# A change to a kernel

A Trainium2 kernel in raw Bass. Each change is traced through the code before it is run; then its result is given, and at the end why.

## The inputs

From the reference program:

~~~python
D_MODEL = 2048
BATCH = 1
SEQ = 1024
DEPTH = 1
DEC_BATCH = 8
DEC_SEQ = 16
PAST_LEN = 1024
CHUNK = 64
WINDOW = 128
WIN_CHUNKS = WINDOW // CHUNK
ATT_WIDTH = D_MODEL // 2
GLA_WIDTH = D_MODEL - ATT_WIDTH
HEAD_DIM = 64
N_HEADS = ATT_WIDTH // HEAD_DIM
N_KV = 4
GQA_REP = N_HEADS // N_KV
N_GLA = 4
GLA_DV = GLA_WIDTH // N_GLA
GLA_DK = GLA_DV // 2
GLA_KW = N_GLA * GLA_DK
GATE_RANK = 16
GATE_TAU = 16.0
EPS = 1e-6
ATT_SCALE = HEAD_DIM ** -0.5
ATT_CACHE = min(WINDOW, PAST_LEN)
IN_SIZES = (ATT_WIDTH, N_KV * HEAD_DIM, N_KV * HEAD_DIM, ATT_WIDTH,
            GLA_KW, GLA_KW, GLA_WIDTH, GLA_WIDTH, GATE_RANK)
IN_TOTAL = sum(IN_SIZES)
SPLITS = tuple(int(s) for s in np.cumsum(IN_SIZES)[:-1])
kernel_name = "hymba_swa_sink_gla_streaming_step"
_drawn_inputs = setup_inputs
def setup_inputs(seed: int = 0) -> dict:
    key = jax.random.key(seed)
    ks = jax.random.split(key, 16)
    f32 = jnp.float32
    nrm = jax.random.normal
    return {
        "x_prompt": nrm(ks[0], (BATCH, SEQ, D_MODEL), f32),
        "x_sample": nrm(ks[1], (DEC_BATCH, DEC_SEQ, D_MODEL), f32),
        "cache_k": nrm(ks[2], (DEPTH, DEC_BATCH, ATT_CACHE, N_KV, HEAD_DIM), f32),
        "cache_v": nrm(ks[3], (DEPTH, DEC_BATCH, ATT_CACHE, N_KV, HEAD_DIM), f32),
        "state_gla": nrm(ks[4], (DEPTH, DEC_BATCH, N_GLA, GLA_DK, GLA_DV), f32) * 0.5,
        "norm_g": 1.0 + 0.02 * nrm(ks[5], (DEPTH, D_MODEL), f32),
        "w_in": nrm(ks[6], (DEPTH, D_MODEL, IN_TOTAL), f32) * D_MODEL ** -0.5,
        "w_gate_up": nrm(ks[7], (DEPTH, GATE_RANK, GLA_KW), f32) * GATE_RANK ** -0.5,
        "b_gate": 0.1 * nrm(ks[8], (DEPTH, GLA_KW), f32),
        "q_norm_g": 1.0 + 0.02 * nrm(ks[9], (DEPTH, HEAD_DIM), f32),
        "k_norm_g": 1.0 + 0.02 * nrm(ks[10], (DEPTH, HEAD_DIM), f32),
        "sinks": 0.5 * nrm(ks[11], (DEPTH, N_HEADS), f32),
        "gla_norm_g": 1.0 + 0.02 * nrm(ks[12], (DEPTH, GLA_DV), f32),
        "w_out": nrm(ks[13], (DEPTH, ATT_WIDTH + GLA_WIDTH, D_MODEL), f32) * (ATT_WIDTH + GLA_WIDTH) ** -0.5,
    }
def setup_inputs(seed=0):
    import zlib
    import numpy as np
    out = dict(_drawn_inputs(seed))
    spreads = {}
    factors = {'q_norm_g': 64.0, 'sinks': 64.0, 'gla_norm_g': 23.926}
    for name, (base, spread) in spreads.items():
        noise = np.random.default_rng([zlib.crc32(name.encode()), seed]).standard_normal(out[name].shape)
        drawn = base * np.exp(spread * noise) if base else spread * noise
        out[name] = __import__('jax').numpy.asarray(drawn.astype(out[name].dtype))
    for name, factor in factors.items():
        out[name] = (out[name] * factor).astype(out[name].dtype)
    return out
~~~

## The kernel

This version passes the check below. Parts that the changes do not touch are left out, as marked.

~~~python
from contextlib import ExitStack
import concourse.bass as bass
from concourse import mybir
P = 128
D_MODEL = 2048
SEQ = 1024
DEC_BATCH = 8
DEC_SEQ = 16
CACHE = 128
HEAD_DIM = 64
N_HEADS = 16
N_KV = 4
GQA = N_HEADS // N_KV
N_GLA = 4
# ... lines 15 to 17 left out
TAU = 16.0
# ... lines 19 to 22 left out
NTP = SEQ // P
# ... lines 24 to 42 left out
LEVELS = (64, 32, 16, 8, 4, 2, 1)
DEC_LEVELS = (8, 4, 2, 1)
# ... lines 45 to 54 left out
M_DIAG = len(LEVELS) * 256
M_SCAN = M_DIAG + 4 * P
M_SCAN_DEC = M_SCAN + 4 * P
M_ALL = M_SCAN_DEC + 4 * P
MASKED = -1.0e30
def project(nc, sem, dram):
    (x_p, x_s, cache_k, cache_v, state, norm_g, w_in, w_up, b_gate, qg, kg, sinks, gla_g, consts, tables,
     win_kp, win_vp, gla_p, win_ks, win_vs, gla_s, h_t, o_t, w_out, y_p, y_s) = dram
    with ExitStack() as ctx:
# ... lines 64 to 71 left out
        work = sb("work", [P, 9216])
        sq_parts = sb("sq_parts", [P, 2 * TN + P], F32R)
        consts_sb = sb("consts_sb", [P, C_MASK0])
        tables_sb = sb("tables_sb", [P, M_ALL], U8)
        w_up_sb = sb("w_up_sb", [LRR + 1, N_GLA * DK])
# ... lines 77 to 97 left out
        banks = [ctx.enter_context(nc.psum_tensor(f"p1_{i}", [P, 512], F32)) for i in range(8)]
# ... lines 99 to 101 left out
        ub = banks[3:8]
# ... lines 103 to 169 left out
        sb_pt = sem("sb_pt")
        sb_s = sem("sb_s")
        sb_w = sem("sb_w")
        sb_xc = sem("sb_xc")
        sb_xt = sem("sb_xt")
        sd_ds = sem("sd_ds")
        sd_gp = sem("sd_gp")
        sd_in = [sem(f"sd_in{i}") for i in range(2)]
        sd_k = sem("sd_k")
        sd_out = [sem(f"sd_out{i}") for i in range(2)]
        sd_q = sem("sd_q")
        sd_up = sem("sd_up")
        sl_a = sem("sl_a")
        sl_b = sem("sl_b")
# ... lines 184 to 190 stand in the diff
        sl_gt = sem("sl_gt")
        sl_ini = sem("sl_ini")
        sl_k = sem("sl_k")
        sl_kt = sem("sl_kt")
        sl_ktok = sem("sl_ktok")
        sl_la = sem("sl_la")
        sl_log = sem("sl_log")
        sl_lr = sem("sl_lr")
        sl_o = sem("sl_o")
        sl_og = sem("sl_og")
        sl_on = sem("sl_on")
        sl_p = sem("sl_p")
        sl_q = sem("sl_q")
        sl_rs = sem("sl_rs")
# ... lines 205 to 210 left out
        sl_vtr = sem("sl_vtr")
        sl_zz = sem("sl_zz")
# ... lines 213 to 247 left out
        def w_raw(j, k, n):
            buf = first_raw if type(j) is int and j == 0 else raw
# ... lines 250 to 253 left out
        def _(sp):
# ... lines 255 to 265 left out
            for half in range(2):
                rows = slice(half * HEAD_DIM, half * HEAD_DIM + HEAD_DIM)
# ... lines 268 to 277 left out
            for half in range(2):
                for gp in range(2):
                    for r in range(GQA):
                        rows = slice(half * HEAD_DIM + r * DEC_SEQ, half * HEAD_DIM + r * DEC_SEQ + DEC_SEQ)
# ... lines 282 to 284 left out
            def load_w(j, col, n):
                for q in range(4):
                    if type(j) is int and j == 1:
# ... lines 288 to 291 left out
            def out_loads():
# ... lines 293 to 304 left out
                def load_pieces(first, last):
                    for p, (q, n, i) in list(enumerate(pieces()))[first:last]:
# ... lines 307 to 316 left out
                for half in range(2):
                    sp.wait_ge(sd_out[half], 16 * N_GLA)
# ... lines 319 to 332 left out
                for g in range(NGRP):
                    for k in range(4 if g == 0 else 0, KT):
# ... lines 335 to 341 left out
                        if piece_after(g, k) is not None:
# ... lines 343 to 347 left out
            def store_item(j, row, n_rows, gates=None):
                for n in range(NG):
# ... lines 350 to 352 left out
                    if gates is None:
# ... lines 354 to 419 left out
        bank_s, bank_t, bank_o = ub[0:2], ub[2:4], ub[4]
        def attend_pe(pe, t, later=0):
            def values():
                pe.wait_ge(sa_v, 16 * t + 16)
                for kt in range(2):
                    for c in range(2):
                        mm = pe.transpose(bank_t[0][:, kt * 256 + c * P:kt * 256 + c * P + P],
                                          a_v[:, c, kt * P:kt * P + P], ident)
                mm.then_inc(sa_vtr, 1)
            def scores(g):
# ... lines 430 to 432 left out
                for half in range(2):
                    rows = slice(half * HEAD_DIM, half * HEAD_DIM + HEAD_DIM)
# ... lines 435 to 438 left out
            def turn(g):
# ... lines 440 to 446 left out
            def outputs(pair):
                pe.wait_ge(sa_pt, 8 * t + (4 * pair + 5))
                pe.wait_ge(sa_out, 2 * t + (pair + 1))
                for kt in range(2):
                    for half in range(2):
                        g = 2 * pair + half
# ... lines 453 to 456 left out
            def at(*stages):
                return lambda: [f(*a) for f, *a in stages]
            stages = {1: at((values,), (scores, 0)), 7: at((scores, 1)), 15: at((turn, 0)), 17: at((scores, 2)),
                      19: at((turn, 1)), 24: at((outputs, 0)), 26: at((scores, 3)), 28: at((turn, 2)),
                      41: at((turn, 3)), 46: at((outputs, 1))}
            return {step + later * (46 - step) // 45: stage for step, stage in stages.items()}
        class attend_act:
            def __init__(self, act):
                self.act = act
            def load(self, t):
                act = self.act
                if type(t) is int and t == 1:
# ... lines 469 to 487 left out
            def exps(self, t, g):
# ... lines 489 to 491 left out
                act.activation(a_es[i], a_sk[i], ACT.Exp).then_inc(sa_e, 1)
                for r in range(GQA):
                    act.activation(a_p[i][:, r, :], a_p[i][:, r, :], ACT.Exp, bias=a_neg[i][:, r:r + 1],
                                   accum_out=a_sum[i][:, r:r + 1]).then_inc(sa_e, 1)
            def copy_probs(self, t, g):
                act = self.act
                if not (type(t) is int and 2 * t + g // 2 == 0):
                    act.wait_ge(sa_o, 2 * t + g // 2)
                for kt in range(2):
                    act.wait_ge(sa_t, 8 * t + (2 * g + kt + 1))
                    act.activation(a_pt[g % 2][:, kt, :], bank_t[kt][:, :], ACT.Copy).then_inc(sa_pt, 1)
            def copy_out(self, t, pair):
                act = self.act
                act.wait_ge(sa_o, 2 * t + (pair + 1))
                act.wait_ge(sa_st, 64 * t + 32 * pair + 16)
                act.activation(a_o, bank_o[:, :], ACT.Copy).then_inc(sa_out, 1)
                act.wait_ge(sa_out, 2 * t + (pair + 2))
                for half in range(2):
                    row = (2 * pair + half) * 256
# ... lines 511 to 513 left out
            def tile(self, t):
                def part_0():
                    self.act.wait_ge(sa_vtr, t + 1)
                    self.act.activation(a_vtok, bank_t[0][:, :].rearrange("p (k n) -> p k n", k=2), ACT.Copy)\
# ... lines 518 to 522 left out
                def part_1():
# ... lines 524 to 527 left out
                    if not (type(t) is int and t == NTP - 1):
# ... lines 529 to 533 left out
        class attend_dve:
# ... lines 535 to 540 left out
            def shift(self, t, g):
# ... lines 542 to 544 left out
                if not (type(t) is int and 4 * t + g < 2):
                    dve.wait_ge(sa_t, 8 * t + (2 * g - 2))
                for r in (0, 2, 1, 3):
                    h = GQA * g + r
                    if r < 2:
                        dve.wait_ge(sa_s, 8 * t + (2 * g + r + 1))
                        dve.nop(nofuse=True)
                    dve.tensor_tensor_reduce(
                        out=a_p[i][:, r, :], in0=bank_s[r % 2][:, (r // 2) * 256:(r // 2) * 256 + 256],
                        in1=a_mask[:, 0, :], scale=1.0, scalar=sink_row[:, h:h + 1], op0=ALU.add, op1=ALU.max,
                        accum_out=a_mx[i][:, r:r + 1]).then_inc(sa_max, 1)
                dve.wait_ge(sa_max, 16 * t + (4 * g + 5))
                dve.tensor_scalar(a_neg[i], a_mx[i], -1.0, None, ALU.mult).then_inc(sa_dv, 1)
                dve.wait_ge(sa_dv, 4 * t + (g + 1))
                dve.tensor_tensor(a_sk[i], sink_row[:, GQA * g:GQA * g + GQA], a_neg[i], ALU.add).then_inc(sa_neg, 1)
            def divide(self, t, g):
# ... lines 561 to 567 left out
                for r in range(GQA):
                    dve.tensor_scalar(a_p[i][:, r, :], a_p[i][:, r, :], a_den[i][:, r:r + 1], None, ALU.mult)\
# ... lines 570 to 581 left out
                    self.dve.tensor_copy(a_mask[:, 0, :], a_mask[:, 1, :]).then_inc(sa_mk, 1)
                    self.divide(t, 3)
                return part_0, part_1, part_2
        def four(x):
            return x.rearrange("p (h n) -> p h n", h=N_GLA)
        l_q, l_k = work[:, 0:512], work[:, 512:1024]
        l_v = work[:, 1024:2048]
        l_vtok = work[:, 2048:3072]
        l_b = work[:, 3072:3584]
        l_e = [work[:, 3584:4096], work[:, 4096:4608]]
        l_z = [work[:, 4608:5120], work[:, 5120:5632]]
        l_att = work[:, 5632:6144]
        l_qe = work[:, 6144:6656]
        l_ktok = work[:, 6656:7168]
# ... lines 596 to 606 stand in the diff
                pe.wait_ge(sl_lr, 16 * t + 16)
                pe.wait_ge(sl_up, 4 * t + 1)
                for h in range(N_GLA):
                    mm = pe.matmul(ub[0][:, h * P:h * P + P], w_up_sb[:, h * P:h * P + P], lr[:, :],
                                   start=True, stop=True)
                mm.then_inc(sl_log, 1)
            def values():
                pe.wait_ge(sl_v, 16 * t + 16)
                pe.wait_ge(sl_on, 4 * t + 1)
                for c in range(8):
# ... lines 617 to 636 stand in the diff
                if i == 1:
# ... lines 638 to 643 stand in the diff
                                   start=True, stop=True)
                mm.then_inc(sl_p, 1)
            def outputs():
                pe.wait_ge(sl_cp, len(LEVELS) * t + len(levels))
                pe.wait_ge(sl_dcp, t + 1)
                pe.wait_ge(sl_vtok, 2 * t + 2)
                for h in range(N_GLA):
                    hs = slice(h * P, h * P + P)
                    out = ub[1 + h // 2][:, (h % 2) * DV:(h % 2) * DV + DV]
                    pe.matmul(out, l_att[:, hs], l_vtok[:, h * DV:h * DV + DV], start=True, stop=False)
                    mm = pe.matmul(out, l_qe[:, hs], l_s[:, h * DV:h * DV + DV], start=False, stop=True)
                    if h % 2:
                        mm.then_inc(sl_o, 1)
                pe.wait_ge(sl_ktok, t + 1)
                for h in range(N_GLA):
                    hs = slice(h * P, h * P + P)
                    mm = pe.matmul(ub[4 * (h // 2)][:, (h % 2) * DV:(h % 2) * DV + DV], l_ktok[:, hs],
                                   l_vtok[:, h * DV:h * DV + DV], start=True, stop=True)
                    if h % 2:
                        mm.then_inc(sl_ds, 1)
            def turn(decoded=False):
                if not decoded:
                    pe.wait_ge(sl_up, 4 * t + 5)
                for c in range(8):
                    if c % 2 == 0:
                        pe.wait_ge(sl_on, 4 * t + (c // 2 + 2))
# ... lines 670 to 679 stand in the diff
                stages[step] = lambda i=i: level(i)
            return stages
        class linear_act:
            def __init__(self, act):
                self.act = act
            def load_lr(self, t):
                self.act.dma_start(lr[0:LRR, :], h_t[LR0:LR0 + LRR, ds(t * P + PAD, P)]).then_inc(sl_lr, 16)
            def load(self, t):
                act = self.act
                cols = ds(t * P + PAD, P)
                act.dma_start(four(l_q), h_t[GQ0:GK0, cols].rearrange("(c p) n -> p c n", p=P)).then_inc(sl_q, 16)
                act.dma_start(four(l_k), h_t[GK0:GV0, cols].rearrange("(c p) n -> p c n", p=P)).then_inc(sl_k, 16)
            def load_v(self, t):
                act = self.act
                if type(t) is int and t == 0:
# ... lines 695 to 697 left out
                act.dma_start(l_v.rearrange("p (c n) -> p c n", c=8),
# ... lines 699 to 707 left out
                act.sem_inc(sl_og, 1)
            def exp(self, t, i, out, in_, scale):
                self.act.activation(out, in_, ACT.Exp, scale=scale / TAU).then_inc(sl_ex, 1)
            def gates(self, t):
                act = self.act
                act.preload_act_table_set("natural_log_exp_and_others")
                act.wait_ge(sl_log, t + 1)
                act.activation(l_e[0], ub[0][:, :], ACT.Abs).then_inc(sl_a, 1)
                act.wait_ge(sl_a, 3 * t + 1)
                act.activation(l_e[0], l_e[0], ACT.Exp, scale=-1.0).then_inc(sl_a, 1)
                act.wait_ge(sl_a, 3 * t + 2)
                act.activation(l_e[0], l_e[0], ACT.Ln, bias=1.0).then_inc(sl_a, 1)
            def values(self, t):
                act = self.act
# ... lines 722 to 727 stand in the diff
                self.exp(t, 0, l_e[0], l_b, 1.0)
                n = DEC_SEQ if dec else P
                act.activation(l_eb[:, 0:4 * P // n], l_b.rearrange("p (m n) -> p m n", n=n)[:, :, n - 1],
                               ACT.Exp, scale=1.0 / TAU).then_inc(sl_eb, 1)
                act.wait_ge(sl_d, (NZ - 1) * t + 1)
                self.exp(t, 1, l_e[1], l_e[1], -1.0)
            def keys(self, t):
                self.act.wait_ge(sl_kt, t + 1)
                self.act.activation(l_ktok, ub[3][:, :], ACT.Copy).then_inc(sl_ktok, 1)
# ... lines 737 to 743 stand in the diff
                for h in range(N_GLA):
                    act.wait_ge(sl_o, 2 * t + (h // 2 + 1))
                    act.activation(l_o[:, h * DV:h * DV + DV], ub[1 + h // 2][:, (h % 2) * DV:(h % 2) * DV + DV],
                                   ACT.Square, accum_out=l_ss[:, h:h + 1]).then_inc(sl_sq, 1)
            def leave(self, t):
                act = self.act
                act.wait_ge(sl_st, 16 * t + 16)
                og = l_og.rearrange("p (h e n) -> p h e n", e=2, n=P)
                for i in range(2):
                    act.wait_ge(sl_gt, 2 * t + (i + 1))
                    bank = ub[3 + i][:, :].rearrange("p (h e n) -> p h e n", e=2, n=P)
                    for e in range(2):
                        act.activation(og[:, 2 * i:2 * i + 2, e, :], bank[:, :, e, :], ACT.Copy,
                                       scale=gn_col[:, e:e + 1]).then_inc(sl_og, 1)
                act.wait_ge(sl_og, 4 * t + 5)
                act.dma_start(o_t[D_MODEL // 2:D_MODEL, ds(t * P, P)].rearrange("(c p) n -> p c n", p=P),
                              l_og.rearrange("p (c n) -> p c n", c=8)).then_inc(sl_st, 16)
            def tile(self, t):
                def part_0():
                    self.gates(t)
                    self.load_lr(t + 1)
                    if not (type(t) is int and t == 0):
                        self.leave(t - 1)
                    self.load_v(t)
                    self.decays(t)
                    self.level(t, 0, LEVELS[0])
                    self.keys(t)
                    for i in range(1, 4):
                        self.level(t, i, LEVELS[i])
                def part_1():
                    self.values(t)
# ... lines 775 to 781 stand in the diff
        class linear_dve:
            def __init__(self, dve):
                self.dve = dve
            def first(self):
                dve = self.dve
                dve.wait_ge(sb_w, 16 * 5)
                dve.memset(l_s, 0.0).then_inc(sl_ini, 1)
                dve.memset(l_att, 0.0).then_inc(sl_ini, 1)
                dve.memset(lr[:, :], 1.0).then_inc(sl_ini, 1)
# ... lines 791 to 801 stand in the diff
                dve.scalar_tensor_tensor(out=l_e[1], in0=ub[0][:, :], scalar=0.0, in1=l_e[0], op0=ALU.min,
                                         op1=ALU.subtract).then_inc(sl_la, 1)
                dve.wait_ge(sl_la, t + 1)
# ... lines 805 to 811 stand in the diff
                dve.wait_ge(sl_ex, NZ * t + 2)
                dve.wait_ge(sl_k, 16 * t + 16)
                dve.tensor_tensor(l_z[0], l_k, l_e[1], ALU.mult).then_inc(sl_zz, 1)
            def level(self, t, i, s):
                dve = self.dve
                dve.wait_ge(sl_ex, NZ * t + (i + 3))
                if i == 1:
# ... lines 819 to 836 stand in the diff
            def variance(self, t):
                dve = self.dve
                dve.wait_ge(sl_sq, 4 * t + 4)
                dve.tensor_scalar(l_var, l_ss, 1.0 / DV, EPS, ALU.mult, ALU.add).then_inc(sl_var, 1)
            def scale_out(self, t):
                dve = self.dve
                dve.wait_ge(sl_rs, t + 1)
                for h in range(N_GLA):
                    dve.tensor_scalar(l_o[:, h * DV:h * DV + DV],
                                      ub[1 + h // 2][:, (h % 2) * DV:(h % 2) * DV + DV],
                                      l_rstd[:, h:h + 1], None, ALU.mult).then_inc(sl_on, 1)
            def state(self, t):
                dve = self.dve
                dve.wait_ge(sl_eb, t + 1)
                for h in range(N_GLA):
                    dve.wait_ge(sl_ds, 2 * t + (h // 2 + 1))
                    sh = l_s[:, h * DV:h * DV + DV]
                    dve.scalar_tensor_tensor(out=sh, in0=sh, scalar=l_eb[:, h:h + 1],
                                             in1=ub[4 * (h // 2)][:, (h % 2) * DV:(h % 2) * DV + DV],
                                             op0=ALU.mult, op1=ALU.add).then_inc(sl_up, 1)
            def tile(self, t):
                def part_0():
                    self.gates(t)
                    self.level(t, 0, LEVELS[0])
                    for i in range(1, 4):
                        self.level(t, i, LEVELS[i])
                        self.take(t, i - 1, LEVELS[i - 1])
                def part_1():
                    for i in range(4, 7):
                        self.level(t, i, LEVELS[i])
                        self.take(t, i - 1, LEVELS[i - 1])
                def part_2():
                    self.take(t, 6, LEVELS[6])
# ... lines 870 to 873 left out
        def linear_pool(pool, t, levels, n):
            pool.wait_ge(sl_b, t + 1)
            for i, (n, at) in enumerate([(n, n - 1)] + [(2 * s, s - 1) for s in levels]):
                if i:
                    pool.wait_ge(sl_zz, NZ * t + i)
                b = l_b.rearrange("p (m n) -> p m n", n=n)
                pool.tensor_tensor(l_e[(i + 1) % 2].rearrange("p (m n) -> p m n", n=n), b,
                                   b[:, :, at:at + 1].to_broadcast([P, 4 * P // n, n]), ALU.subtract)\
                    .then_inc(sl_d, 1)
        def linear_rstd(pool, t):
            pool.wait_ge(sl_var, t + 1)
            pool.tensor_tensor(l_rstd, l_var, mhalf[:, 0:1].to_broadcast([P, N_GLA]), ALU.pow).then_inc(sl_rs, 1)
        T = NTP
        HALF = DEC_BATCH // 2
        d_s = [work[:, 0:1024], work[:, 4608:5632]]
        d_q = work[:, 3584:4608]
        d_q_own = work[:, 3584:4736].rearrange("p (s m) -> p s m", m=P + DEC_SEQ)[:, :, 0:DEC_SEQ]
        d_k = l_v
        d_bank = ub[3:5]
        class decode_pe:
# ... lines 894 to 901 stand in the diff
            def half(self, h, half):
                pe = self.pe
                out = ub[1 + h // 2][:, (h % 2) * DV:(h % 2) * DV + DV]
                vh = l_vtok[:, h * DV:h * DV + DV]
                if half == 0:
                    pe.wait_ge(sl_cp, len(LEVELS) * T + len(DEC_LEVELS))
                    pe.wait_ge(sl_dcp, T + 1)
                    pe.wait_ge(sl_vtok, 2 * T + 2)
                    pe.wait_ge(sd_q, h + 2)
                    pe.matmul(out, l_att[:, h * P:h * P + P], vh, start=True, stop=False)
                pe.wait_ge(sd_in[half], 16 * (h + 1))
                for i in range(HALF):
                    s = half * HALF + i
                    mm = pe.matmul(out, d_q[:, s * P:s * P + P], d_s[half][:, i * DV:i * DV + DV],
# ... lines 916 to 927 left out
            def out(self):
                def turn():
                    self.pe.wait_ge(sd_up, DEC_BATCH * N_GLA)
                    linear_stages(self.pe, T)[-1](decoded=True)
                return {24: turn}
        class decode_act:
            def __init__(self, act, lin):
                self.act, self.lin = act, lin
# ... lines 936 to 938 left out
                    .then_inc(sd_in[half], 16)
            def store(self, h, half):
                self.act.wait_ge(sd_up, DEC_BATCH * h + HALF * half + HALF)
                self.act.dma_start(gla_s[half * HALF:half * HALF + HALF, h].rearrange("s d e -> d s e"),
                                   d_s[half].rearrange("p (s e) -> p s e", s=HALF)).then_inc(sd_out[half], 16)
            def levels(self):
                act, lin = self.act, self.lin
                def part_0():
                    lin.gates(T)
                    lin.leave(T - 1)
                    lin.load_v(T)
                    act.wait_ge(sl_up, 4 * NTP + 1)
                    act.dma_start(gla_p.rearrange("h d e -> d h e"), l_s.rearrange("p (h e) -> p h e", h=N_GLA))\
                       .then_inc(sd_gp, 16)
# ... lines 953 to 962 stand in the diff
                    self.load(0, 1)
                return part_0, part_1, lambda: None
            def head(self, h):
                def part_0():
                    if h:
                        self.act.wait_ge(sd_out[1], 16 * h)
                        self.load(h, 1)
                def part_2():
                    self.store(h, 1)
                    if h + 1 < N_GLA:
                        self.act.wait_ge(sd_out[0], 16 * (h + 1))
                        self.load(h + 1, 0)
                return part_0, lambda: self.store(h, 0), part_2
            def out(self):
                def part_0():
                    act = self.act
                    act.wait_ge(sd_ds, 4 * N_GLA)
                    for h in range(N_GLA):
                        act.activation(l_o[:, h * DV:h * DV + DV],
                                       ub[1 + h // 2][:, (h % 2) * DV:(h % 2) * DV + DV],
                                       ACT.Square, accum_out=l_ss[:, h:h + 1]).then_inc(sl_sq, 1)
                return part_0, lambda: self.lin.leave(T), lambda: None
            def end(self):
                for half in range(2):
                    self.act.wait_ge(sd_out[half], 16 * N_GLA)
                self.act.wait_ge(sd_gp, 16)
                self.act.wait_ge(sl_st, 16 * (NT + 1))
        class decode_dve:
            def __init__(self, dve, lin):
                self.dve, self.lin = dve, lin
            def levels(self):
                dve, lin = self.dve, self.lin
                def part_0():
                    dve.wait_ge(sl_o, 2 * NTP)
                    dve.memset(l_att, 0.0).then_inc(sl_ini, 1)
                    dve.wait_ge(sl_ini, 4)
                    lin.gates(T, dec=True)
                    lin.level(T, 0, DEC_LEVELS[0])
                    for i in range(1, len(DEC_LEVELS)):
                        lin.level(T, i, DEC_LEVELS[i])
                        lin.take(T, i - 1, DEC_LEVELS[i - 1])
                def part_1():
                    lin.take(T, len(DEC_LEVELS) - 1, DEC_LEVELS[-1])
                    dve.memset(d_q, 0.0).then_inc(sd_q, 1)
                return part_0, part_1, lambda: None
            def head(self, h):
                dve = self.dve
                def part_0():
                    if h:
                        dve.wait_ge(sd_ds, 4 * h)
                    else:
                        dve.wait_ge(sd_q, 1)
                        dve.wait_ge(sl_ktok, T + 1)
                        dve.wait_ge(sl_vtok, 2 * T + 2)
                        dve.wait_ge(sl_eb, T + 1)
                    dve.tensor_copy(d_q_own, l_qe[:, h * P:h * P + P].rearrange("p (s n) -> p s n", n=DEC_SEQ))\
                       .then_inc(sd_q, 1)
                    for s in range(DEC_BATCH):
                        ins = dve.tensor_scalar(d_k[:, s * P:s * P + P], l_ktok[:, h * P:h * P + P],
                                                seq_col[:, s:s + 1], None, ALU.mult)
                    ins.then_inc(sd_k, 1)
                return part_0, lambda: self.update(h, 0), lambda: self.update(h, 1)
            def update(self, h, half):
                dve = self.dve
                for i in range(HALF):
# ... lines 1028 to 1030 left out
                    dve.scalar_tensor_tensor(out=sh, in0=sh, scalar=l_eb[:, m:m + 1],
                                             in1=d_bank[i // 2][:, (i % 2) * DV:(i % 2) * DV + DV],
                                             op0=ALU.mult, op1=ALU.add).then_inc(sd_up, 1)
            def out(self):
                def part_0():
                    self.lin.variance(T)
                    self.lin.scale_out(T)
# ... lines 1038 to 1056 left out
        kb, vb, sb_, pb, nb = ub
        ob = sb_
        def cached_pe(pe, b, first=False):
            def exports():
                pe.wait_ge(sb_in, 16 * 8)
                pe.wait_ge(sa_out, 2 * NTP + 1)
                for i, x in enumerate((b_kp, b_vp, b_kn, b_vn)):
                    for c in range(2):
                        mm = pe.transpose(ub[i][:, c * P:c * P + P], x[:, c, :], ident)
                    mm.then_inc(sb_xt, 1)
            def keys():
# ... lines 1068 to 1074 left out
            def scores():
                pe.wait_ge(sb_ks, b + 1)
                pe.nop(nofuse=True)
                for gp in range(2):
                    for half in range(2):
                        rows = slice(half * HEAD_DIM, half * HEAD_DIM + HEAD_DIM)
# ... lines 1081 to 1083 left out
            def turn():
# ... lines 1085 to 1091 left out
            def outputs():
                pe.wait_ge(sb_cv, 16 * b + 16)
                pe.wait_ge(sb_pc, 2 * b + 2)
                for g in range(N_KV):
                    cols = slice((g // 2) * P + (g % 2) * HEAD_DIM, (g // 2) * P + (g % 2) * HEAD_DIM + HEAD_DIM)
                    dims = slice(g * HEAD_DIM, g * HEAD_DIM + HEAD_DIM)
# ... lines 1098 to 1100 left out
            def first_keys():
                exports()
                pe.wait_ge(sb_xc, 4)
                keys()
            return {12: first_keys if first else keys, 20: scores, 32: turn, 42: outputs}
        class cached_act:
# ... lines 1107 to 1111 left out
            def first(self):
# ... lines 1113 to 1126 left out
                for i in range(4):
                    act.wait_ge(sb_xt, i + 1)
                    act.activation(b_ex[i], ub[i][:, 0:256], ACT.Copy).then_inc(sb_xc, 1)
# ... lines 1130 to 1134 left out
            def sequence(self, b):
                act = self.act
                more = not (type(b) is int and b == DEC_BATCH - 1)
                def part_0():
                    act.wait_ge(sb_kt, b + 1)
                    act.activation(b_ks[:, :, 0:CACHE], kb[:, 0:256].rearrange("p (g n) -> p g n", g=2), ACT.Copy)
                    act.activation(b_vnew, vb[0:DEC_SEQ, 0:256], ACT.Copy).then_inc(sb_ks, 1)
# ... lines 1142 to 1144 left out
                    act.activation(b_es, b_sk, ACT.Exp)
                    for gp in range(2):
                        act.activation(b_p[:, gp, :], sb_[:, gp * KEYS:gp * KEYS + KEYS], ACT.Exp,
                                       bias=b_neg[:, gp:gp + 1], accum_out=b_sum[:, gp:gp + 1]).then_inc(sb_e, 1)
                    act.wait_ge(sb_pt, 2 * b + 1)
                    act.activation(b_ptc, pb[:, 0:256], ACT.Copy).then_inc(sb_pc, 1)
                    act.wait_ge(sb_pt, 2 * b + 2)
                    act.activation(b_ptn, nb[0:DEC_SEQ, 0:256], ACT.Copy).then_inc(sb_pc, 1)
                    act.wait_ge(sb_av, b + 2)
                    act.activation(b_o[:, :, ds(b * DEC_SEQ, DEC_SEQ)],
                                   ob[0:HEAD_DIM, 0:256].rearrange("p (h n) -> p h n", h=N_HEADS), ACT.Copy)\
# ... lines 1156 to 1159 left out
            def last(self):
                self.act.wait_ge(sb_oc, DEC_BATCH)
                self.act.dma_start(o_t[0:D_MODEL // 2, SEQ:TOK].rearrange("(h d) n -> d h n", d=HEAD_DIM), b_o)\
                    .then_inc(sb_w, 16)
                self.act.wait_ge(sb_w, 16 * 5)
        class cached_dve:
# ... lines 1166 to 1170 left out
            def sequence(self, b):
                dve = self.dve
                def part_0():
# ... lines 1174 to 1184 left out
                    dve.tensor_scalar(b_neg, b_mn, -1.0, None, ALU.mult).then_inc(sb_dv, 1)
                    dve.wait_ge(sb_dv, 5 * b + 3)
                    dve.tensor_tensor(b_sk, sink_dec[:, :], b_neg, ALU.add).then_inc(sb_neg, 1)
                def part_1():
# ... lines 1189 to 1193 left out
                    for gp in range(2):
                        dve.tensor_scalar(b_p[:, gp, :], b_p[:, gp, :], b_den[:, gp:gp + 1], None, ALU.mult)\
# ... lines 1196 to 1198 left out
        def _(pool):
# ... lines 1200 to 1209 left out
            pool.tensor_copy(tables_sb[:, :], work[:, 2 * D_MODEL:2 * D_MODEL + M_ALL]).then_inc(s_tables, 1)
# ... lines 1211 to 1215 left out
            with pool.Fori(J_GLA, J_LEV) as j:
                linear_pool(pool, j - J_GLA, LEVELS, P)
                split(pool, j + 1)
                linear_rstd(pool, j - J_GLA)
            linear_pool(pool, T, DEC_LEVELS, DEC_SEQ)
            with pool.Fori(J_LEV + 1, J_LEV + 2 + N_GLA) as j:
                split(pool, j)
            linear_rstd(pool, T)
            with pool.Fori(J_LEV + 2 + N_GLA, 1 + N_ITEMS) as j:
                split(pool, j)
        @block.scalar
        def _(act):
# ... lines 1228 to 1230 left out
            def high_halves(t):
                for b in range(4):
                    act.wait_ge(s_xt, 4 * t + (b + 5))
                    act.activation(x_hi[:, 4 * b:4 * b + 4, t * P:t * P + P],
                                   xt_bank[b][:, :].rearrange("p (k n) -> p k n", k=4), ACT.Copy)\
# ... lines 1236 to 1250 left out
            def item_norm_b(j, n):
# ... lines 1252 to 1255 left out
                act.activation(sq_hi, tmp_a, ACT.Copy).then_inc(s_sqhi, 1)
# ... lines 1257 to 1297 left out
            cached.last()
# ... lines 1299 to 1304 left out
            item_late(J_LEV, item_silu, item_silu, decode.levels())
            for h in range(N_GLA):
                item(J_LEV + 1 + h, item_silu, item_silu, decode.head(h))
            item(J_LEV + 1 + N_GLA, item_silu, item_silu, decode.out())
            with act.Fori(J_LEV + 2 + N_GLA, 1 + N_ITEMS) as j:
                item(j, item_silu, item_silu)
            def high(first, last):
                for p, (q, n, i) in list(enumerate(pieces()))[first:last]:
# ... lines 1313 to 1317 left out
                    act.activation(x_hi[:, 4 * q + 2 * i:4 * q + 2 * i + 2, n * TN:n * TN + TN],
                                   piece_sb[:, p % SLOTS, :, :], ACT.Copy).then_inc(t_mhi, 1)
            def high_w(g, k):
# ... lines 1321 to 1326 left out
                act.activation(o_hi[k % 4], o_raw[k % 4], ACT.Copy).then_inc(t_whi, 1)
# ... lines 1328 to 1334 left out
            for g in range(NGRP):
                for k in range(4 if g == 0 else 0, KT):
                    high_w(g, k)
                    if piece_after(g, k) is not None:
                        high(piece_after(g, k), piece_after(g, k) + 1)
        @block.tensor
        def _(pe):
# ... lines 1342 to 1350 left out
            def item(j, cols, norm=False, norm_before=False, stages={}):
                for n in range(NG):
                    group(j, n, cols, norm, norm_before, stages)
            def group(j, n, cols, norm=False, norm_before=False, stages={}, ks=range(KT)):
                pe.wait_ge(s_staged, NG * j + (n + 1))
                for k in ks:
                    if n * KT + k in stages:
                        stages[n * KT + k]()
# ... lines 1359 to 1364 left out
                    tok = slice(n * TN, n * TN + TN)
# ... lines 1366 to 1395 left out
            group(0, NG - 1, P, stages={(NG - 1) * KT + 7: lambda: sum_squares(0, 0),
# ... lines 1397 to 1403 left out
            item(J_ATT, P, stages=attend_pe(pe, 0))
            with pe.Fori(J_ATT + 1, J_DEC) as j:
                item(j, P, stages=attend_pe(pe, j - J_ATT))
            item(J_DEC, P, stages=cached_pe(pe, 0, True))
            with pe.Fori(J_DEC + 1, J_GLA) as j:
                item(j, P, stages=cached_pe(pe, j - J_DEC))
            item(J_GLA, P, stages=linear_pe(pe, 0, True))
            with pe.Fori(J_GLA + 1, J_GLA + NTP) as j:
                item(j, P, stages=linear_pe(pe, j - J_GLA))
            decode = decode_pe(pe)
            item(J_LEV, P, stages=decode.levels())
            for h in range(N_GLA):
                item(J_LEV + 1 + h, P, stages=decode.head(h))
            item(J_LEV + 1 + N_GLA, P, stages=decode.out())
            with pe.Fori(J_LEV + 2 + N_GLA, 1 + N_ITEMS) as j:
                item(j, P)
            pe.wait_ge(sl_og, 4 * NT + 1)
            def out_chunk(n, g, parity):
                out = [banks[(3 + 3 * parity + t) % 8][:, 0:WCH] for t in range(NG)]
                tok = [slice(n * TN + t * P, n * TN + t * P + P) for t in range(NG)]
                for k in range(KT):
# ... lines 1425 to 1433 left out
                    for t in range(NG):
# ... lines 1435 to 1437 left out
                        elif k == KT - 1:
# ... lines 1439 to 1444 left out
        def _(dve):
# ... lines 1446 to 1454 left out
            def variance(t):
                dve.wait_ge(s_ss, t + 1)
                dve.tensor_scalar(var[:, :], ss[:, t % 2:t % 2 + 1], 1.0 / D_MODEL, EPS, ALU.mult, ALU.add)\
# ... lines 1458 to 1460 left out
            for t in range(NT):
                dve.wait_ge(s_rstd, t + 1)
                dve.scalar_tensor_tensor(out=x_buf[t % 3], in0=x_buf[t % 3], scalar=rstd[:, 0:1],
                                         in1=g_row, op0=ALU.mult, op1=ALU.mult).then_inc(s_xn, 1)
# ... lines 1465 to 1474 left out
            dve.tensor_scalar(gq_col[:, 0:1], gq_col[:, 0:1], HEAD_DIM ** -0.5, None, ALU.mult)\
# ... lines 1476 to 1478 left out
            def staging_free(j, n):
                if not (type(j) is int and j == 0):
                    dve.wait_ge(s_store[n], 16 * j)
            def done(ins):
                ins.then_inc(s_staged, 1)
# ... lines 1484 to 1487 left out
            def scaled(j, n):
                wait_acc(dve, j, n)
                staging_free(j, n)
                done(dve.tensor_scalar(stage[n], acc[n][:, 0:TN], DK ** -0.5, None, ALU.mult))
            def normed(which):
                def run(j, n):
# ... lines 1494 to 1496 left out
                    dve.tensor_scalar(tmp_b, ss_bank[:, 0:TN], 1.0 / HEAD_DIM, EPS, ALU.mult, ALU.add)\
# ... lines 1498 to 1502 left out
                    done(dve.scalar_tensor_tensor(out=stage[n], in0=acc[n][:, 0:TN],
                                                  scalar=gq_col[:, which:which + 1], in1=stage[n],
                                                  op0=ALU.mult, op1=ALU.mult))
                return run
            def gated(prompt_only):
                def run(j, n):
# ... lines 1509 to 1514 left out
                    done(dve.tensor_tensor(stage[n][:, 0:m], stage[n][:, 0:m], tmp_silu[n][:, 0:m], ALU.mult))
# ... lines 1516 to 1564 left out
            item_late(J_LEV, silu, silu_g, decode.levels())
            for h in range(N_GLA):
                item(J_LEV + 1 + h, silu_g, silu_g, decode.head(h))
            item(J_LEV + 1 + N_GLA, silu_g, silu_g, decode.out())
            with dve.Fori(J_LEV + 2 + N_GLA, 1 + N_ITEMS) as j:
                item(j, silu_g, silu_g)
            def low(first, last):
                for p, (q, n, i) in list(enumerate(pieces()))[first:last]:
                    k = 4 * q + 2 * i
                    piece = piece_sb[:, p % SLOTS, :, :]
                    if is_gated_late(q, n):
                        dve.wait_ge(t_dec, 16)
                        dve.wait_ge(t_piece[p % SLOTS], 16 * (p // SLOTS) + 16)
                        dve.tensor_tensor(piece[:, :, TN - P:TN], piece[:, :, TN - P:TN],
                                          o_dec[:, k - KT // 2:k - KT // 2 + 2, :], ALU.mult).then_inc(t_mul, 1)
                    dve.wait_ge(t_mhi, p + 1)
                    m = (slice(None), slice(k, k + 2), slice(n * TN, n * TN + TN))
# ... lines 1582 to 1604 left out
            for g in range(NGRP):
                for k in range(4 if g == 0 else 0, KT):
# ... lines 1607 to 1610 left out
                    if piece_after(g, k) is not None:
# ... lines 1612 to 1622 left out
        def sem(name):
            return ctx.enter_context(nc.semaphore(name))
# ... lines 1625 to 1629 left out
def shape_constants():
# ... lines 1631 to 1635 left out
    mask = np.zeros((P, 2 * P), np.float32)
    mask[:CHUNK, 3 * CHUNK:] = MASKED
    mask[CHUNK:, :CHUNK] = MASKED
    c[:, C_MASK:] = mask
    mask = mask.copy()
    mask[:, :P] = MASKED
    c[:, C_MASK0:C_MASK] = mask
    m = np.zeros((P, M_ALL), np.float32)
    for i, s in enumerate(LEVELS):
        n = P // (2 * s)
        pairs = np.kron(np.eye(n), np.concatenate([np.ones((s, s)), np.zeros((s, s))]))
        m[:, i * 256:i * 256 + 256] = np.tile(pairs, (1, N_GLA))
    m[:, M_DIAG:M_SCAN] = np.tile(np.eye(P), (1, N_GLA))
# ... lines 1649 to 1653 left out
_OUTS = [(1, SEQ, D_MODEL), (DEC_BATCH, DEC_SEQ, D_MODEL),
         (1, 1, CACHE, N_KV, HEAD_DIM), (1, 1, CACHE, N_KV, HEAD_DIM), (1, 1, N_GLA, DK, DV),
         (1, DEC_BATCH, CACHE, N_KV, HEAD_DIM), (1, DEC_BATCH, CACHE, N_KV, HEAD_DIM),
         (1, DEC_BATCH, N_GLA, DK, DV)]
# ... lines 1658 to 1674 left out
~~~

## The check

Each version is built for the chip and then run in the instruction-level simulator with its race detector on. The run must end, and the outputs must be finite and agree with the reference within bounds. A version can fail by a data race, a semaphore race, a deadlock, NaN or inf, wrong values, a read of memory that it has not written, or a refusal by the build. The simulator fills memory that was never written with NaN and refuses most reads of bytes that still belong to an earlier tile.

## Change 1, to the kernel above

~~~diff
--- before.py
+++ after.py
@@ -184,7 +184,7 @@
         sl_cp = sem("sl_cp")
         sl_d = sem("sl_d")
         sl_dcp = sem("sl_dcp")
-        sl_dg = sem("sl_dg")
+        sl_qc = sem("sl_qc")
         sl_ds = sem("sl_ds")
         sl_eb = sem("sl_eb")
         sl_ex = sem("sl_ex")
@@ -596,11 +596,15 @@
         l_s = work[:, 7168:8192]
         l_og = work[:, 8192:9216]
         l_o = l_v
+        QW = P + P // 2
+        l_qz = l_v[:, 0:N_GLA * QW].rearrange("p (h n) -> p h n", h=N_GLA)
         l_eb = small[:, 40:72]
         l_ss, l_var, l_rstd = small[:, 76:80], small[:, 80:84], small[:, 84:88]
         NZ = 2 + len(LEVELS)
         def halves(x, s):
             return x.rearrange("p (n two s) -> p n two s", two=2, s=s)
+        def last_bank(i, pair):
+            return ub[4 - i % 2] if pair else ub[0]
         def linear_stages(pe, t, dec=False):
             levels = DEC_LEVELS if dec else LEVELS
             def logits():
@@ -617,20 +621,20 @@
                     mm = pe.transpose(ub[1 + c // 4][:, (c % 4) * P:(c % 4) * P + P], l_v[:, c * P:c * P + P], ident)
                     if c % 4 == 3:
                         mm.then_inc(sl_vtr, 1)
-            def diagonal():
-                pe.wait_ge(sl_q, 16 * t + 16)
-                pe.wait_ge(sl_k, 16 * t + 16)
-                pe.wait_ge(sl_la, t + 1)
-                for h in range(N_GLA):
-                    hs = slice(h * P, h * P + P)
-                    mm = pe.matmul(ub[0][:, hs], l_k[:, hs], l_q[:, hs], start=True, stop=True)
-                mm.then_inc(sl_dg, 1)
             def keys():
                 pe.wait_ge(sl_zz, NZ * t + 2)
                 pe.wait_ge(sl_og, 4 * t + 1)
                 for h in range(N_GLA):
                     mm = pe.transpose(ub[3][:, h * P:h * P + P], l_z[0][:, h * P:h * P + P], ident)
                 mm.then_inc(sl_kt, 1)
+            def last(i):
+                pe.wait_ge(sl_k, 16 * t + 16)
+                pe.wait_ge(sl_qc, t + 1)
+                pe.wait_ge(sl_la, t + 1)
+                for h in range(N_GLA):
+                    mm = pe.matmul(last_bank(i, h // 2)[:, (h % 2) * QW:(h % 2) * QW + QW], l_k[:, h * P:h * P + P],
+                                   l_qz[:, h, :], start=True, stop=True)
+                mm.then_inc(sl_p, 1)
             def level(i):
                 s = levels[i]
                 pe.wait_ge(sl_zz, NZ * t + (i + 3))
@@ -638,6 +642,9 @@
                     pe.wait_ge(sl_ktok, t + 1)
                 if i >= 2:
                     pe.wait_ge(sl_cp, len(LEVELS) * t + (i - 1))
+                if i == len(levels) - 1:
+                    last(i)
+                    return
                 for h in range(N_GLA):
                     z = l_z[(i + 1) % 2][:, h * P:h * P + P]
                     mm = pe.matmul(ub[4 - i % 2][:, h * 64:h * 64 + 64], z, halves(z, s)[:, :, 1, :],
@@ -670,10 +677,10 @@
                     mm = pe.transpose(ub[3 + c // 4][:, (c % 4) * P:(c % 4) * P + P], l_o[:, c * P:c * P + P], ident)
                     if c % 4 == 3:
                         mm.then_inc(sl_gt, 1)
-            return logits, values, diagonal, keys, level, outputs, turn
+            return logits, values, keys, level, outputs, turn
         def linear_pe(pe, t, first=False):
-            logits, values, diagonal, keys, level, outputs, _ = linear_stages(pe, t)
-            stages = {6: logits, 14: diagonal, 22: keys, 30: values, 47: outputs}
+            logits, values, keys, level, outputs, _ = linear_stages(pe, t)
+            stages = {6: logits, 22: keys, 30: values, 47: outputs}
             if not first:
                 stages[9] = linear_stages(pe, t - 1)[-1]
             for i, step in enumerate((23, 25, 28, 32, 35, 38, 42)):
@@ -722,6 +729,8 @@
                 for i in range(2):
                     act.wait_ge(sl_vtr, 2 * t + (i + 1))
                     act.activation(l_vtok[:, i * 512:i * 512 + 512], ub[1 + i][:, :], ACT.Copy).then_inc(sl_vtok, 1)
+                act.wait_ge(sl_q, 16 * t + 16)
+                act.activation(l_qz[:, :, 0:P], four(l_q), ACT.Copy).then_inc(sl_qc, 1)
             def decays(self, t, dec=False):
                 act = self.act
                 act.wait_ge(sl_b, t + 1)
@@ -737,7 +746,8 @@
             def level(self, t, i, s):
                 self.act.wait_ge(sl_d, (NZ - 1) * t + (i + 2))
                 e = halves(l_e[i % 2], s)
-                self.act.activation(e[:, :, 0, :], e[:, :, 0, :], ACT.Exp, scale=-1.0 / TAU)
+                if s > 1:
+                    self.act.activation(e[:, :, 0, :], e[:, :, 0, :], ACT.Exp, scale=-1.0 / TAU)
                 self.exp(t, i + 2, e[:, :, 1, :], e[:, :, 1, :], 1.0)
             def squares(self, t):
                 act = self.act
@@ -775,7 +785,7 @@
                     for i in range(4, 7):
                         self.level(t, i, LEVELS[i])
                 def part_2():
-                    self.act.wait_ge(sl_zz, NZ * t + NZ)
+                    self.act.wait_ge(sl_p, len(LEVELS) * t + len(LEVELS))
                     self.load(t + 1)
                     self.squares(t)
                 return part_0, part_1, part_2
@@ -791,11 +801,6 @@
                 dve.wait_ge(sl_ini, 3)
                 dve.sem_inc(sl_up, 1)
                 dve.sem_inc(sl_on, 1)
-            def copy_diagonal(self, t):
-                dve = self.dve
-                dve.wait_ge(sl_dg, t + 1)
-                dve.nop(nofuse=True)
-                dve.copy_predicated(l_att, tables_sb[:, M_DIAG:M_DIAG + 512], ub[0][:, :]).then_inc(sl_dcp, 1)
             def gates(self, t, dec=False):
                 dve = self.dve
                 dve.wait_ge(sl_a, 3 * t + 3)
@@ -805,7 +810,6 @@
                 m = M_SCAN_DEC if dec else M_SCAN
                 dve.tensor_tensor_scan(l_b, tables_sb[:, m:m + 512], l_e[1], 0.0, ALU.mult, ALU.add)\
                    .then_inc(sl_b, 1)
-                self.copy_diagonal(t)
                 dve.wait_ge(sl_ex, NZ * t + 1)
                 dve.wait_ge(sl_q, 16 * t + 16)
                 dve.tensor_tensor(l_qe, l_q, l_e[0], ALU.mult).then_inc(sl_zz, 1)
@@ -819,18 +823,44 @@
                     dve.wait_ge(sl_kt, t + 1)
                 if i >= 2:
                     dve.wait_ge(sl_p, len(LEVELS) * t + (i - 1))
+                if s == 1:
+                    dve.wait_ge(sl_vtr, 2 * t + 2)
+                    odd = [x.rearrange("p (h n two) -> p h n two", h=N_GLA, two=2)[:, :, :, 1] for x in (l_q, l_e[i % 2])]
+                    dve.tensor_tensor(l_qz[:, :, P:QW], odd[0], odd[1], ALU.mult).then_inc(sl_zz, 1)
+                    return
                 z, e, q, k = (halves(x, s) for x in (l_z[(i + 1) % 2], l_e[i % 2], l_q, l_k))
                 dve.tensor_tensor(z[:, :, 0, :], k[:, :, 0, :], e[:, :, 0, :], ALU.mult)
                 dve.tensor_tensor(z[:, :, 1, :], q[:, :, 1, :], e[:, :, 1, :], ALU.mult).then_inc(sl_zz, 1)
+            def take_last(self, t, i, m):
+                dve = self.dve
+                for pair in range(2):
+                    att = l_att[:, pair * 256:pair * 256 + 256]
+                    bank = last_bank(i, pair)[:, 0:2 * QW].rearrange("p (h n) -> p h n", h=2)
+                    ins = dve.copy_predicated(att.rearrange("p (h n two) -> p h n two", h=2, two=2)[:, :, :, 1],
+                                              tables_sb[:, m + pair * P:m + pair * P + P]
+                                              .rearrange("p (h n) -> p h n", h=2), bank[:, :, P:QW])
+                ins.then_inc(sl_cp, 1)
+                dve.wait_ge(sl_cp, len(LEVELS) * t + (i + 1))
+                dve.nop(nofuse=True)
+                for pair in range(2):
+                    att = l_att[:, pair * 256:pair * 256 + 256]
+                    bank = last_bank(i, pair)[:, 0:2 * QW].rearrange("p (h n) -> p h n", h=2)
+                    mask = tables_sb[:, M_DIAG + pair * 256:M_DIAG + pair * 256 + 256]
+                    ins = dve.copy_predicated(att.rearrange("p (h n) -> p h n", h=2),
+                                              mask.rearrange("p (h n) -> p h n", h=2), bank[:, :, 0:P])
+                ins.then_inc(sl_dcp, 1)
             def take(self, t, i, s):
                 dve = self.dve
                 if i:
                     dve.wait_ge(sl_cp, len(LEVELS) * t + i)
-                else:
-                    dve.wait_ge(sl_dcp, t + 1)
+                elif not (type(t) is int and t == 0):
+                    dve.wait_ge(sl_dcp, t)
                 dve.wait_ge(sl_p, len(LEVELS) * t + (i + 1))
                 dve.nop(nofuse=True)
                 m = LEVELS.index(s) * 256
+                if s == 1:
+                    self.take_last(t, i, m)
+                    return
                 dve.copy_predicated(halves(l_att, s)[:, :, 1, :],
                                     tables_sb[:, m:m + 256].rearrange("p (n s) -> p n s", s=s),
                                     ub[4 - i % 2][:, 0:256].rearrange("p (n s) -> p n s", s=s)).then_inc(sl_cp, 1)
@@ -894,8 +924,8 @@
             def __init__(self, pe):
                 self.pe = pe
             def levels(self):
-                logits, values, diagonal, keys, level, _, _ = linear_stages(self.pe, T, dec=True)
-                stages = {3: logits, 6: linear_stages(self.pe, T - 1)[-1], 12: diagonal, 18: keys, 32: values}
+                logits, values, keys, level, _, _ = linear_stages(self.pe, T, dec=True)
+                stages = {3: logits, 6: linear_stages(self.pe, T - 1)[-1], 18: keys, 24: values}
                 for i, step in enumerate((20, 22, 25, 28)):
                     stages[step] = lambda i=i: level(i)
                 return stages
@@ -953,10 +983,11 @@
                     lin.decays(T, dec=True)
                     lin.level(T, 0, DEC_LEVELS[0])
                     lin.keys(T)
-                    for i in range(1, len(DEC_LEVELS)):
+                    for i in range(1, len(DEC_LEVELS) - 1):
                         lin.level(T, i, DEC_LEVELS[i])
+                    lin.values(T)
+                    lin.level(T, len(DEC_LEVELS) - 1, DEC_LEVELS[-1])
                 def part_1():
-                    lin.values(T)
                     act.wait_ge(sl_zz, NZ * T + 2 + len(DEC_LEVELS))
                     act.wait_ge(sl_p, len(LEVELS) * T + len(DEC_LEVELS))
                     self.load(0, 0)
~~~

### Trace

1. The diff, in order.
 - `sl_dg` becomes `sl_qc`, so the semaphore count is unchanged.
 - `QW` = 192. `l_qz` = `l_v[:, 0:768]` viewed [P,4,192]. `last_bank` gives ub[0] for pair 0 and ub[4] (i=6) or ub[3] (i=3) for pair 1.
 - PE: `diagonal` is removed. `last(i)` replaces the s=1 level. The stages are re-listed.
 - ACT: `values` adds a copy of l_q into `l_qz` (`sl_qc`). `level` skips the even half at s=1. `part_2` waits `sl_p` in place of `sl_zz`.
 - DVE: `copy_diagonal` is removed. `level` has an s==1 branch. `take_last` is new. The `sl_dcp` wait in `take` changes.
 - Decode: PE `values` moves from step 32 to 24. ACT `values` moves ahead of the last level.

2. Does the algebra hold at s=1? The pool computes `b - b[:, :, at:at+1]` with n=2, at=0, so the even position holds 0 and its Exp is 1. Unscaled `l_k` is therefore exactly the old z for keys. The odd query needs q times Exp((b_odd - b_even)/TAU). ACT still forms that in `e[:, :, 1, :]`, and DVE multiplies `odd[0], odd[1]`. The raw even half has no reader in the s==1 branch. Buffer parity: level 6 reads l_e[0], and pool trip i=7 writes l_e[(8)%2=0]. Decode level 3 reads l_e[1], and pool trip i=4 writes l_e[5%2=1]. They agree.

3. Shapes. l_q as (4, 64, 2)[..., 1] is [P,4,64], and `l_qz[:, :, 128:192]` is [P,4,64]. Each matmul is 128 by 192, at offset 0 or 192 in its bank. The end is column 384, or 1536 B of 2048. In `take_last`, att 256 as (2,64,2)[...,1] is [P,2,64], the mask of 128 columns is [P,2,64], and the bank slice is [P,2,64]. The mask at `m + pair*128` holds two heads of 64 columns. The diagonal part is [P,2,128] for out, mask and data. Only one data tensor is in PSUM, and only TensorE, ACT and DVE touch it. All start=True groups here are single matmuls, so clearing the bank's bits, which the Trainium skill's PSUM page describes, harms no partial sum.

4. Who writes `l_qz` before `last` reads it? Columns 0:128 come from ACT after `sl_vtr` 2t+2 and `sl_q` 16t+16, published by `sl_qc` t+1. Columns 128:192 come from DVE after `sl_vtr` 2t+2, published by `sl_zz`. Count: l_qe 1, l_z[0] 2, levels 3 to 9. PE waits NZ*t+(6+3) = 9t+9; at t=0 that is 9, at t=4 it is 45. In decode it waits 72+6, the fourth level's increment. The two writers use disjoint columns.

5. Is `l_v` dead when `l_qz` overwrites it? Its transposes signal `sl_vtr` at c=3 and c=7, and both writers wait for 2t+2. Afterwards `squares` writes `l_o` = `l_v` only after `sl_o`, raised by PE matmuls behind `last`. Matmuls complete in program order, as the Trainium skill's TensorE page states, and those `sl_o` matmuls also stand behind `sl_cp` and `sl_dcp`. In decode, `d_k` = `l_v` is written by DVE after `take` waited `sl_p` 56+4, so PE has finished reading. That closes through `sl_p`.

6. Bank ub[0] for pair 0. Logits are read by ACT Abs and by the DVE `scalar_tensor_tensor` that raises `sl_la`; `last` waits `sl_la` t+1, and the Abs precedes through `sl_a`. The next writer is the state product in `outputs`, after `sl_dcp` t+1. Pair 1 at i=6 uses ub[4], last used by level 4; the PE wait is `sl_cp` 7t+5, takes 0 to 4. Meanwhile take 5 reads ub[3]. Decode i=3 uses ub[3]; the wait `sl_cp` 56+2 covers take 1. Take 2 then reads ub[4], a different bank. No two engines share a bank here.

7. `l_att`. The diagonal used to be written first, and take 0 waited for it. Now take 0 waits `sl_dcp` t, the previous tile's diagonal; at t=0 the memset is covered by `sl_ini` 3. Could take 0 at t overwrite data that `outputs(t-1)` reads? DVE `scale_out(t-1)` waited `sl_rs`, hence `sl_var`, `sl_sq` 4t, hence all `sl_o`. In decode the memset waits `sl_o` 16, which implies `sl_dcp` 8 through PE, and take 0 waits `sl_dcp` 8. Inside `take_last`, `sl_cp` reaches 7t+7 and the wait is 7t+7 (decode 56+4) before the diagonal copies. Within each pass the pairs are disjoint halves.

8. The removed block held waits on `sl_dg` and, on PE, `sl_q`, `sl_k`, `sl_la`. `sl_k` and `sl_la` reappear in `last`; `sl_q` is waited by ACT before the copy. `l_qe` overwriting the previous tile's data is still covered by the `sl_o` chain of step 7.

9. `load(t + 1)` overwrites l_q and l_k. Is the old `sl_zz` wait missed? `sl_p` 7t+7 follows `last`, which waited `sl_zz` 9t+9 (DVE reads of l_q and l_k done) and `sl_qc` (ACT read done), and PE's own l_k reads are complete. In decode, `load(0, 0)` into work[0:1024] waits `sl_p` 56+4, which implies the same.

10. Deadlock in a prompt tile. PE order: values 30, levels 3 to 6 at 32, 35, 38, 42. ACT part_1 runs values, then levels 4 to 6. DVE level 6 needs `sl_ex`, `sl_p` 7t+5 (step 35) and `sl_vtr` (step 30), all earlier than 42. ACT part_2 waits for step 42, and it already had to wait for step 47 through `sl_o`.

11. Deadlock in decode. ACT now waits for PE step 24 inside part_0. PE before 24 needs keys (`sl_zz` 74) at 18, level 0 at 20 and level 1 at 22 (`sl_ktok`, `sl_zz` 76). ACT issued levels 0, keys, 1 and 2 before `values`, and `load_v(T)` precedes. `sl_on` 33 = 1+32 is met by tile 7. ACT level 2 needs pool trip 3 (`sl_zz` 75), from DVE level 0. DVE level 3 then waits for ACT level 3, which waits for step 24. DVE's own take 1 and earlier stand before it, and of the takes level 2 at PE step 25 needs only take 0, `sl_cp` 57. Could the projection between 18 and 24 need ACT or DVE? The group wait `s_staged` is taken at step 16, before keys at 18 which ACT already awaited, and DVE part_0 already awaited step 25 through take 2. The pool splits the next item's weights before its decode work. `item_late` is left out, but nothing printed adds a cycle.

12. Unpacking: six functions are returned, and both callers take six names, while `[-1]` is still `turn`. No printed line outside the removed ones uses `sl_dg`. The new copies in `take_last` stand behind waits followed by `nop(nofuse=True)`, like the old ones.

13. Weighing: no fault was found. The riskiest access is `l_qz` living inside `l_v`, closed by the `sl_vtr` 2t+2 waits before it and `sl_o` after it. The next is the earlier decode `values`, closed by PE step 24 preceding `level(3)` at 28. The forecast is that the version passes, with the left-out `item_late` as the remaining doubt.

Verdict before the run: it passes the check (chance of passing: 88 in 100).

### Result

The version passed the check.

## Why change 1 passed

A near version failed with a data race:

~~~text
RaceCondition: Single-core race (core 0)
READ(work) without proper synchronization with prior op WRITE(work) that updates sl_k to 32, but this READ only waited on sl_k >= 16. The prior op is SDMA packets on HWDGE queue of Activation (qActDynamicHW) engines 0,1,2,3,4,5,6,7,8,9,10,11,12,13,14,15 (#102 on engine 0).
Prior Instruction I-2087 : ACT DMACopy out=[dt.float32@work_set+512:[[9216, 128], [128, 4], [1, 128]]] in=[dt.float32@h_t_set+3932416:[[1280, 128], [163840, 4], [1, 128]]] queue=qActDynamicHW mode=Copy oob_is_err=True cce_op=AluOpType.bypass single_packet=False ant_dge_precooked=True  update:S[sl_k]+=16
[cut]
~~~

From that version to this one:

~~~diff
--- before.py
+++ after.py
@@ -786,5 +786,5 @@
                         self.level(t, i, LEVELS[i])
                 def part_2():
-                    self.act.wait_ge(sl_zz, NZ * t + NZ)
+                    self.act.wait_ge(sl_p, len(LEVELS) * t + len(LEVELS))
                     self.load(t + 1)
                     self.squares(t)
~~~

The easiest place to break is the reload of `l_k`. The s=1 level used to multiply a scaled copy in `l_z`. Now `last` feeds the tensor engine `l_k[:, h * P:h * P + P]` itself, which lengthens the buffer's life until those matmuls complete. `self.load(t + 1)` overwrites it by DMA.

The near version issued that load after `sl_zz` reached `NZ * t + NZ`, which is 9 at t=0. That increment is DVE's product into `l_qz`; PE's `level(6)` waits for it before it calls `last(6)`, so it orders nothing behind the matmuls. The message fits: I-2087 writes `work` at +512, 4 by 128 columns, exactly `l_k`, and takes `sl_k` to 32. The reader waited only for `sl_k >= 16`, which is `16 * t + 16` at t=0. The reader is not named; it is likely a matmul of `last(6)` in tile 0.

The passing line waits for `sl_p` 7t+7, 7 at t=0, attached to the last of those matmuls. Matmuls complete in program order, as the Trainium skill's TensorE page states, so all four reads are over. Through PE's waits before those matmuls, on `sl_zz` in `level` and on `sl_qc` in `last`, the DVE and ACT reads of `l_q` are over too.

The deciding rule is read from the code: a buffer that engines read may be reloaded only when the reload is ordered after the completion of all those reads.

On a chip. No chip run of this version is shown, and a pass in the simulator leaves that open.

The trace in hindsight. The forecast was right. Step 9 decided it: `sl_p` 7t+7 stands behind the matmuls' `l_k` reads and, through `last`, the `sl_zz` and `sl_qc` conditions. One statement is false. Step 11: "The pool splits the next item's weights before its decode work". The last trip of the printed loop runs `split(pool, j + 1)` for J_LEV, the decode levels' own item; J_LEV+1 is split after `linear_pool(pool, T, DEC_LEVELS, DEC_SEQ)`. The conclusion survives, since the step concerns J_LEV. Step 7 leaned on the place of `scale_out(t-1)` in the DVE tile, which is left out. The pass settles the `item_late` doubt in the simulator.

To carry over. When a change makes an engine read an input buffer directly instead of a derived copy, check that the wait before that buffer's reload is on the new reader's completion, not on the producer that the reader itself waits for.
